# A change to a kernel

A Trainium2 kernel in raw Bass for eight cores. Each change is traced through the code before it is run; then its result is given, and at the end why.

## The inputs

From the reference program:

~~~python
D_MODEL = 2048
BATCH = 4
SEQ = 4096
DEPTH = 1
HEAD_DIM = 64
N_HEADS_SWA = 16
N_KV_SWA = 2
N_HEADS_FOX = 16
WINDOW = 128
BLOCK = 128
D_FF = 5632
CONV_WIDTH = 3
EPS = 1e-6
D_SWA = N_HEADS_SWA * HEAD_DIM
D_KV_SWA = N_KV_SWA * HEAD_DIM
D_FOX = N_HEADS_FOX * HEAD_DIM
D_MIX = D_SWA + D_FOX
D_IN = D_SWA + 2 * D_KV_SWA + 3 * D_FOX + N_HEADS_FOX
def setup_inputs(seed: int = 0) -> dict:
    key = jax.random.key(seed)
    ks = jax.random.split(key, 17)
    f32 = jnp.float32
    nrm = lambda k, shape, s: jax.random.normal(k, shape, f32) * s
    gain = lambda k, n: 1.0 + 0.05 * jax.random.normal(k, (DEPTH, n), f32)
    return {
        "x": jax.random.normal(ks[0], (BATCH, SEQ, D_MODEL), f32),
        "pre_mix_g": gain(ks[1], D_MODEL),
        "w_in": nrm(ks[2], (DEPTH, D_MODEL, D_IN), D_MODEL ** -0.5),
        "b_forget": 2.0 + 0.5 * jax.random.normal(ks[3], (DEPTH, N_HEADS_FOX), f32),
        "sinks": nrm(ks[4], (DEPTH, N_HEADS_SWA), 1.0),
        "grp_swa_g": gain(ks[5], D_SWA),
        "grp_fox_g": gain(ks[6], D_FOX),
        "w_out": nrm(ks[7], (DEPTH, D_MIX, D_MODEL), D_MIX ** -0.5),
        "post_mix_g": gain(ks[8], D_MODEL),
        "pre_ffn_g": gain(ks[9], D_MODEL),
        "w_up": nrm(ks[10], (DEPTH, D_MODEL, 2 * D_FF), D_MODEL ** -0.5),
        "conv_w": nrm(ks[11], (DEPTH, CONV_WIDTH, 2 * D_FF), CONV_WIDTH ** -0.5),
        "conv_b": nrm(ks[12], (DEPTH, 2 * D_FF), 0.02),
        "w_down": nrm(ks[13], (DEPTH, D_FF, D_MODEL), D_FF ** -0.5),
        "post_ffn_g": gain(ks[14], D_MODEL),
    }
~~~

## The kernel

This version passes the check below. Parts that the changes do not touch are left out, as marked.

~~~python
import numpy as np
from contextlib import ExitStack
import concourse.bass as bass
import concourse.mybir as mybir
from concourse.bass_utils import run_bass_kernel_spmd
F32 = mybir.dt.float32
BF16 = mybir.dt.bfloat16
AF = mybir.ActivationFunctionType
ALU = mybir.AluOpType
D = 2048
DIN = 4368
DFF = 5632
NH = 16
HD = 64
EPS = 1e-6
# ... lines 16 to 22 left out
def build_program():
    nc = bass.Bass("TRN2", target_bir_lowering=False)
    def din(name, shape):
        return nc.dram_tensor(name, list(shape), F32, kind="ExternalInput").ap()
    def scratch(name, shape, dt):
        return nc.dram_tensor(name, list(shape), dt, kind="Internal").ap()
# ... lines 29 to 32 left out
    w_out = din("w_out", [4, 128, 16, 512])
# ... lines 34 to 57 left out
    q_d = scratch("q_d", [8, 128, 2, NQ], BF16)
    qa_d = scratch("qa_d", [8, 128, NQ], BF16)
    ka_d = scratch("ka_d", [128, 8, 512], BF16)
    va_d = scratch("va_d", [8, 128, 4, 192], BF16)
# ... lines 62 to 67 stand in the diff
            return root.enter_context(nc.semaphore(name))
        BASE, END = 16512, 229344
        class Place:
            def __init__(self, start, stop):
                self.at, self.stop = start, stop
            def tile(self, name, shape, dt):
                size = (4 if dt == F32 else 2)
                for n in shape[1:]:
                    size *= n
                size = -(-size // 32) * 32
                assert self.at + size <= self.stop, (name, self.at, size, self.stop)
                t = nc.alloc_sbuf_tensor_at(name, list(shape), dt, offset=self.at)
                self.at += size
                return t
        def at(name, shape, dt, offset):
            return nc.alloc_sbuf_tensor_at(name, list(shape), dt, offset=offset)
        const = Place(BASE, END)
        identb = const.tile("identb", [128, 128], BF16)
        tri = const.tile("tri_s", [128, 128], BF16)
        onesb = const.tile("onesb", [128, 16], BF16)
        ggT = const.tile("ggT_s", [128, 16], F32)
        esink = const.tile("esink", [128, 8], F32)
        negb = const.tile("negb", [16, 1], F32)
        flag = const.tile("flag_s", [128, 2], F32)
        hm = const.tile("hm_s", [8, 1], F32)
        hone = const.tile("hone_s", [128, 8], F32)
        cwT = const.tile("cwT_s", [128, 2 * NFC, 3], F32)
        cbT = const.tile("cbT_s", [128, 2 * NFC], F32)
# ... lines 96 to 103 stand in the diff
        p = Place(C1, END)
        hTo = p.tile("hTo", [128, 16, NQ], BF16)
        hTx = p.tile("hTx", [128, 16, 2048], BF16)
        WX = p.at + 2 * 8192
# ... lines 108 to 126 left out
        t3 = p.tile("t3", [128, 3], BF16)
        tf = p.tile("tf", [128, 3], F32)
# ... lines 129 to 163 stand in the diff
        p = Place(X0, END)
        Wo = [p.tile(f"Wo{i}", [128, 16, 512], BF16) for i in range(4)]
        p = Place(A0 + 12320, END)
        mix = [p.tile(f"mix{i}", [128, D], F32) for i in range(4)]
        xs_m = [p.tile(f"xm{i}", [128, D], F32) for i in range(2)]
        h2 = [p.tile(f"h2{i}", [128, D], BF16) for i in range(2)]
# ... lines 170 to 175 stand in the diff
              + [at("Wd10", [128, 4, 512], BF16, X0 + 49216)])
        Wu = [at(f"Wu{i}", [128, 16, 2, 128], BF16, X0 + 16384 + 8192 * i) for i in range(3)]
        yt = [[at(f"yt{i}{j}", [128, 342], F32, X0 + 40960 + 1376 * (2 * i + j)) for j in range(2)] for i in range(3)]
        ev = [[at(f"ev{i}", [128, 512], F32, X0 + 40960 + 2048 * i) for i in range(3)]
# ... lines 180 to 186 left out
        x1l.append(p.tile("x1l1", [128, D], F32))
        ev.append([p.tile(f"ew{i}", [128, 512], F32) for i in range(6)])
        st = ExitStack()
        with st:
            bank = st.enter_context(nc.psum_tensor("bank", [128, 8, 512], F32))
# ... lines 192 to 195 left out
        const_in, constc_in, g_in, wc_in, sp_st, sp_in, fill_st, c_st = (
            sem(n) for n in ("const_in", "constc_in", "g_in", "wc_in", "sp_st", "sp_in", "fill_st", "c_st"))
        x_in = [sem(f"x_in{i}") for i in range(3)]
        w_in_s = [sem(f"w_in{i}") for i in range(3)]
        stg_st = [sem(f"stg_st{i}") for i in range(4)]
        vst_st = [sem(f"vst_st{i}") for i in range(2)]
        pe_tr, pe_mm, act_n, act_tr, act_ev, act_f, dve_n, dve_tr, dve_ev, dve_hb, dve_c = (
            sem(n) for n in ("pe_tr", "pe_mm", "act_n", "act_tr", "act_ev", "act_f", "dve_n", "dve_tr", "dve_ev",
                             "dve_hb", "dve_c"))
        kv_in = [[sem(f"kv_in{i}{j}") for j in range(4)] for i in range(2)]
        q_in = [sem(f"q_in{i}") for i in range(3)]
# ... lines 207 to 214 stand in the diff
        wu_in = [sem(f"wu_in{i}") for i in range(3)]
        wd_in = [sem(f"wd_in{i}") for i in range(11)]
        ev_st = [[sem(f"ev_st{i}") for i in range(5)], [sem(f"ew_st{i}") for i in range(6)]]
        pool_v, dve_neg = sem("pool_v"), sem("dve_neg")
# ... lines 219 to 226 stand in the diff
                             "pool_fin"))
        def end_stage(e, k):
            e.drain().then_inc(stage, 1)
            e.wait_ge(stage, 5 * (k + 1))
        QG = [(0, 412), (412, 412), (824, 412), (1236, 412), (1648, 408)]
# ... lines 232 to 239 left out
        jobs, prog_p = [], []
# ... lines 241 to 263 left out
                    add_job("v", j, t, b0)
        for kind in ("q", "qa"):
# ... lines 266 to 271 stand in the diff
            if j[0] == "v":
                return 4 + j[1]
# ... lines 274 to 279 left out
        def job_engine(n):
            if jobs[n][0] == "f":
                return "act"
            return "act" if n % 2 == 1 and jobs[n][0][0] != "c" else "dve"
# ... lines 284 to 306 left out
        units, unit_job, jobs_a = [], [], []
        last_u = {}
# ... lines 309 to 324 left out
        def job_of(u):
            return ("x" if u[0] == "d" else u[0], u[1], u[2])
        for n, u in enumerate(units):
            last_u[job_of(u)] = n
        aseq = []
# ... lines 330 to 337 left out
        n_v = tally([n for k, n in aseq if k == "V"])
        fin_a = [job_of(units[n]) for k, n in aseq if k == "V" and n == last_u[job_of(units[n])]]
# ... lines 340 to 349 left out
        n_mul = tally([n for n, u in enumerate(units) if u[0] in "wh"])
        last_s = {}
# ... lines 352 to 357 stand in the diff
        H_TILES = [0, 1, 2, 3, 4, 5, 7]
        def block_rows(s):
            return 8 if s == 4 else 128
        def block_place(s):
            n = s if s < 4 else s - 1
            return n // 4, n % 4
        prog_f, pend = [], []
        def emit(atom):
            prog_f.append(atom)
            for item in pend:
                item[0] -= 1
            while pend and min(i[0] for i in pend) <= 0:
                k = min(range(len(pend)), key=lambda q: (pend[q][0], q))
                prog_f.append(pend.pop(k)[1])
        def finish(s, lag_b, lag_t):
# ... lines 373 to 379 stand in the diff
                for nt in range(4):
                    for s in blocks:
                        emit(("op", s, nt))
# ... lines 383 to 416 left out
        prods, f_bank, f_prev, ring = [], {}, {}, 0
        in_bank = [None] * 8
        def use(key, b):
            prods.append(key)
# ... lines 421 to 428 stand in the diff
                for tb in range(8):
# ... lines 430 to 432 left out
        n_pf = tally(prods)
# ... lines 434 to 439 left out
        n_up = tally([a for a in prog_f if a[0] == "up"])
        n_dn = tally([k for k in prods if k[0] == "dn"])
        n_fn = tally([a[1:] for a in prog_f if a[0] == "fin"])
        n_x = tally([s for s in range(17)])
# ... lines 444 to 451 stand in the diff
                e.wait_ge(dve_p, n_op0[key[:3]])
            elif key[0] == "tr" and key[2] == 0:
                e.wait_ge(dve_ft, n_tr[key[1]])
            elif key[0] == "tr":
                e.wait_ge(act_ft, n_tr[key[1]])
            elif key[0] == "up":
                e.wait_ge(dve_y, n_y[key])
            else:
                e.wait_ge(dve_dn, n_dn[key])
# ... lines 461 to 554 left out
        def o_pair(j):
            b = 4 + 2 * obank[j]
            return bank[:, b, :], bank[:, b + 1, :]
# ... lines 558 to 603 left out
        def pe_values(e, n):
# ... lines 605 to 625 left out
            else:
                e.wait_ge(dve_m, n_mul[n])
                for hd, O in enumerate((OA, OB)):
# ... lines 629 to 632 left out
                    for ii in range(4):
                        for k in range(2):
                            c0 = 224 + 4 * ii + 2 * k
                            x = e.matmul(O[:, 8 + 2 * ii:10 + 2 * ii], lhsT=Va[:, ii, k, v], rhs=P[:, hd, c0:c0 + 2],
                                         start=(k == 0), stop=(k == 1))
            x.then_inc(pe_v, 1)
        def pe_a(e):
# ... lines 640 to 674 stand in the diff
                    s = a[1]
                    r = block_rows(s)
                    e.wait_ge(dve_h2, n_b[s])
                    for half in range(2):
                        key = a + (half,)
                        wait_f_evicted(e, f_prev[key])
# ... lines 681 to 685 left out
                elif a[0] == "up":
                    _, ps, fc, g = a
# ... lines 688 to 693 left out
                    for part in range(2):
                        key = a + (part,)
                        wait_f_evicted(e, f_prev[key])
                        B = bank[:, f_bank[key], :]
# ... lines 698 to 742 left out
        def act_p_stage(e):
            act_norm_p(e, 0)
            act_norm_p(e, 1)
            for a in prog_p:
# ... lines 747 to 756 left out
                elif a[0] == "job" and job_engine(a[1]) == "act":
# ... lines 758 to 780 left out
                    else:
# ... lines 782 to 785 left out
                        e.activation(out=stg[s][:, 0:w], in_=B[:, 0:w], func=AF.Copy,
                                     scale=0.125 if j[0][0] == "q" else 1.0).then_inc(act_ev, 1)
        def act_a_stage(e):
# ... lines 789 to 791 left out
            for n, u in enumerate(units):
# ... lines 793 to 797 left out
                if n >= 4:
                    e.wait_ge(pe_v, n_v[n - 4])
                S = s_pair(n)
                if kind in "xd":
                    c0 = b * 128 if kind == "d" else 0
                    e.activation(out=Pt[n % 4][:, :, c0:512], in_=S[:, :, c0:512], func=AF.Exp).then_inc(act_e, 1)
                else:
                    if n_mul[n] >= 2:
                        e.wait_ge(dve_m, n_mul[n] - 1)
                    if kind == "w":
                        e.activation(out=eta[:], in_=S, func=AF.Exp).then_inc(act_e, 1)
# ... lines 809 to 816 stand in the diff
            def gelu(a):
                n = n_up[a] - 1
# ... lines 819 to 829 stand in the diff
                    r = block_rows(s)
                    col = 32 if s == 4 else 2 * (s if s < 4 else s - 1)
                    x = n_x[s] - 1
                    e.wait_ge(pe_f, n_pf[a + (0,)])
                    if nt == 0 and x >= 4:
                        e.wait_ge(dve_h2, n_b[s - 4])
                        e.wait_ge(x1_st[x % 4], 16 * n_x1(s - 4))
                    e.activation(out=mix[x % 4][0:r, nt * 512:(nt + 1) * 512], in_=bank[0:r, f_bank[a + (0,)], :],
                                 func=AF.Identity, scale=rr[0:r, col:col + 1]).then_inc(act_p, 1)
                elif a[0] in ("a", "b"):
# ... lines 840 to 848 left out
                    e.activation(out=junk2[0:r, :], in_=mix[x % 4][0:r, :], func=AF.Square,
                                 accum_out=sth[0:r, k:k + 1])
                    act_root(e, sth[0:r, k:k + 1], sth[0:r, k + 1:k + 2], 1.0 / D, act_q)
                elif a[0] == "tr":
# ... lines 853 to 855 left out
                    T = tbank[:, f_bank[a + (1,)], :, :]
# ... lines 857 to 925 left out
        def dve_p_stage(e):
# ... lines 927 to 929 left out
            for a in prog_p:
# ... lines 931 to 950 left out
                elif a[0] == "ca":
                    e.wait_ge(sp_in, 16)
                    e.wait_ge(pool_z, 1)
                    e.tensor_tensor_scan(out=cs[:], data0=spc[:], data1=zc[:], initial=0.0, op0=ALU.add, op1=ALU.add)
                    e.drain()
                    dve_split(e, cs[:, 511:512], [t3[:, q:q + 1] for q in range(3)], tf[:, 0:1])
                    e.drain().then_inc(dve_c, 1)
                elif job_engine(a[1]) == "dve":
                    n = a[1]
                    j = jobs[n]
                    B = bank[:, n % 6, :]
                    e.wait_ge(pe_mm, n + 1)
                    if j[0] == "c1":
                        e.tensor_copy(out=tf[:], in_=B[:, 0:3]).then_inc(dve_ev, 1)
# ... lines 965 to 979 left out
                    elif j[0] in ("va", "v"):
# ... lines 981 to 986 left out
                        e.tensor_copy(out=vst[s][:].rearrange("p b (k d) -> p b k d", d=64)[:, b0:4, 0:3:2, :],
                                      in_=B[:, b0 * 128:512].rearrange("p (b k d) -> p b k d", k=2, d=64)).then_inc(dve_ev, 1)
                    else:
                        s = (n_stg[n] - 1) % 4
                        if n_stg[n] > 4:
                            e.wait_ge(stg_st[s], stg_dmas[stg_order[n_stg[n] - 5]])
# ... lines 993 to 1033 stand in the diff
            vp = Va[:, :, 0:2, :].rearrange("p s b c -> p s (b c)")
            vx0, vx1 = (vx[:, q, :, :, :].rearrange("p s b c -> p s (b c)") for q in range(2))
            e.tensor_scalar(out=kp, in0=kx[:, 0, :, :], scalar1=flag[:, 0:1], scalar2=None, op0=ALU.mult)
            e.tensor_scalar(out=vp, in0=vx0, scalar1=flag[:, 0:1], scalar2=None, op0=ALU.mult)
            e.drain()
            e.scalar_tensor_tensor(out=kp[:, 1:4, :], in0=kx[:, 1, 1:4, :], scalar=flag[:, 1:2], in1=kp[:, 1:4, :],
                                   op0=ALU.mult, op1=ALU.add)
# ... lines 1041 to 1070 stand in the diff
            def product(a):
                _, ps, fc, g = a
                n = n_up[a] - 1
                e.wait_ge(act_g, n + 1)
                if ps == 0 and fc == 6 and g == 0:
                    for q in range(4):
                        e.wait_ge(x1_st[q], 64)
                    e.wait_ge(act_ft, 17)
                e.drain()
# ... lines 1080 to 1086 stand in the diff
                elif a[0] == "op":
                    _, s, nt = a
                    r = block_rows(s)
                    col = 33 if s == 4 else 2 * (s if s < 4 else s - 1) + 1
                    e.wait_ge(act_p, n_op0[a])
                    e.wait_ge(pe_f, n_pf[a + (1,)])
# ... lines 1093 to 1117 left out
                elif a[0] == "tr":
                    s = a[1]
                    e.wait_ge(pe_f, n_pf[a + (0,)])
                    T = tbank[:, f_bank[a + (0,)], :, :]
# ... lines 1122 to 1208 left out
        def pool_p_stage(e):
# ... lines 1210 to 1215 left out
            for a in prog_p:
# ... lines 1217 to 1219 left out
                elif a[0] == "hb":
                    e.wait_ge(dve_n, NB_P)
# ... lines 1222 to 1227 stand in the diff
                        if n_val % 4 == 0:
                            m, hd = n_val // 8, n_val // 4 % 2
                            e.wait_ge(pe_mm, a[1])
                            for r0, r1_ in ((64, 67), (70, 128)):
# ... lines 1232 to 1240 left out
        def pool_a_stage(e):
            for q in qas + qah:
                e.memset(q[64:128, 0, :], 0.0)
# ... lines 1244 to 1278 stand in the diff
                    e.wait_ge(xm_in[s % 2], 16 * (s // 2 + 1))
                    e.tensor_tensor(out=mix[s % 4][0:r, :], in0=mix[s % 4][0:r, :], in1=xs_m[s % 2][0:r, :],
                                    op=ALU.add).then_inc(pool_x1, 1)
                elif a[0] == "wofree":
                    if a[1] in (1, 2):
                        e.wait_ge(pe_f, n_pf[("op", 16, a[1], 1)])
                    for u in {1: (0, 1), 2: (2,)}.get(a[1], ()):
                        load_up(u)
                elif a[0] == "up":
                    _, ps, fc, g = a
# ... lines 1289 to 1291 left out
                elif a[0] == "wd0":
                    _, ps, k = a
# ... lines 1294 to 1296 left out
                elif a[0] == "dn":
                    _, ps, nt = a
# ... lines 1299 to 1326 left out
        def gpsimd(e):
            e.dma_start(out=identb[:], in_=ident_d[:, :]).then_inc(constc_in, 16)
            e.dma_start(out=Wc[:], in_=wc_d).then_inc(wc_in, 16)
            for dst, src in ((tri, tri_d), (selm, selm_d), (selh, selh_d)):
                e.dma_start(out=dst[:], in_=src[:, :]).then_inc(constc_in, 16)
# ... lines 1332 to 1339 left out
            pool_f_stage(e)
# ... lines 1341 to 1346 stand in the diff
            load_x(1)
            load_x(2)
            for dst, src in ((ggT[:], ggT_d[:, :]), (esink[:], sinkT_d[:, :]), (negb[:], b_forget[:, :]),
                             (flag[:], flag_d[:, :]), (hm[:], hm_d[:, :]), (hone[:], hone_d[:, :]),
                             (cwT[:], cwT_d.rearrange("p (c k) -> p c k", k=3)), (cbT[:], cbT_d[:, :])):
                e.dma_start(out=dst, in_=src).then_inc(const_in, 16)
            e.wait_ge(dve_n, 1)
            load_x(3)
            for a in prog_p:
# ... lines 1356 to 1360 left out
                elif a[0] == "hb":
                    e.wait_ge(sp_st, 16 * 8)
# ... lines 1363 to 1368 stand in the diff
                    if j[0] == "f":
# ... lines 1370 to 1387 left out
                    else:
# ... lines 1389 to 1398 left out
                        else:
# ... lines 1400 to 1403 left out
                            elif j[0] == "qa":
                                c0 = QG[j[2]][0]
                                e.dma_start(out=qa_d[j[1], :, c0:c0 + w], in_=stg[s][:, 0:w]).then_inc(stg_st[s], 16)
                            else:
                                for hd in range(2):
                                    if j[0] == "k":
                                        dst = k_d[j[1], j[2], 0:64, hd, :]
                                    else:
# ... lines 1412 to 1417 stand in the diff
                e.wait_ge(vst_st[s], vst_total[s])
            e.wait_ge(c_st, 16 * n_c)
        def sync_a_stage(e):
            def load_pair(m):
                if m >= 2:
                    e.wait_ge(pe_v, last_v_of_pair[m - 2])
                    e.wait_ge(dve_m, max(n_mul[n] for n in n_mul if units[n][1] == m - 2))
# ... lines 1425 to 1457 left out
            for m in range(8):
# ... lines 1459 to 1465 left out
                    load_pair(m + 1)
# ... lines 1467 to 1472 stand in the diff
                    src = xh_d[:, :]
                else:
                    i, tb = block_place(s)
                    r0 = 2 * i * 512 + tb * 128
                    src = xx[r0:r0 + 128, :]
# ... lines 1478 to 1483 stand in the diff
                if a[0] == "a":
                    s = a[1]
                    e.wait_ge(pool_x1, n_a[s])
                    if s != 4:
                        i, tb = block_place(s)
                        r0 = i * 512 + tb * 128
                        e.dma_start(out=x1_d[r0:r0 + 128, :], in_=mix[s % 4][:]).then_inc(x1_st[s % 4], 16)
                    if s + 2 < 17:
                        load_xm(s + 2)
                elif a[0] in ("dn", "dl"):
# ... lines 1494 to 1497 left out
                    for tb in (range(8) if a[0] == "dn" else [a[1]]):
                        k = n_dn[("dn", ps, nt, tb)] - 1
                        e.wait_ge(dve_dn, k + 1)
                        r0 = ps * 1024 + tb * 128
# ... lines 1502 to 1504 left out
                elif a[0] == "fl":
                    _, ps, tb = a
# ... lines 1507 to 1567 left out
        before = g[2 * i] - 1
# ... lines 1569 to 1595 left out
    w_out = np.asarray(inputs["w_out"], np.float32)[0]
    w_out = np.concatenate([w_out[:1024].reshape(16, 64, D)[swa].reshape(1024, D), w_out[1024:]], axis=0)
# ... lines 1598 to 1608 left out
    al = np.zeros((8, 128, 2, 256), np.float32)
    for m in range(8):
        for hd in range(2):
# ... lines 1612 to 1642 left out
        m["hone"] = np.tile(1.0 - hm.T, (128, 1))
# ... lines 1644 to 1654 left out
~~~

## The check

Each version is built for the chip and then run in the instruction-level simulator with its race detector on. The run must end, and the outputs must be finite and agree with the reference within bounds. A version can fail by a data race, a semaphore race, a deadlock, NaN or inf, wrong values, a read of memory that it has not written, or a refusal by the build. The simulator fills memory that was never written with NaN and refuses most reads of bytes that still belong to an earlier tile.

## Change 1, to the kernel above

~~~diff
--- before.py
+++ after.py
@@ -62,6 +62,7 @@
     sp_d = scratch("sp_d", [16, 4096], F32)
     x1_d = scratch("x1_d", [T_OWN, D], F32)
     y_d = scratch("y_d", [T_OWN, D], F32)
+    wo_d = scratch("wo_d", [4, 128, 16, 512], BF16)
     root = ExitStack()
     with root:
         def sem(name):
@@ -96,8 +97,6 @@
         st3 = const.tile("st3", [128, 24], F32)
         ssd = const.tile("ssd", [128, 64], F32)
         onh = const.tile("onh", [128, 16, 8], BF16)
-        sqh = const.tile("sqh", [128, 16], F32)
-        sqhb = const.tile("sqhb", [128, 16], BF16)
         sth = const.tile("sth", [128, 16], F32)
         rr = const.tile("rr", [128, 34], F32)
         C1 = const.at
@@ -129,35 +128,32 @@
         off = p.tile("off", [128, 1], F32)
         h6 = p.tile("h6", [128, 6], BF16)
         nh6 = p.tile("nh6", [128, 6], BF16)
+        wof = [p.tile(f"wof{i}", [128, 2, 512], F32) for i in range(2)]
+        wob = [p.tile(f"wob{i}", [128, 2, 512], BF16) for i in range(3)]
         p = Place(C1, END)
         on2 = [p.tile(f"on{i}", [128, 16, 1028], BF16) for i in range(2)]
         X0 = p.at
         X1 = X0 + 53312
         A0 = X1
         p = Place(X0, END)
-        Kb = [None, None]
-        Vb = [None, None]
+        Kb, Vb, al, qh, qah = [], [], [], [], []
         for i in range(2):
-            Kb[i] = p.tile(f"Kb{i}", [128, 8, 2, 512], BF16)
-            Vb[i] = p.tile(f"Vb{i}", [128, 32, 192], BF16)
+            if i == 1:
+                p.at = X0 + 32768
+            Kb.append(p.tile(f"Kb{i}", [128, 8, 2, 512], BF16))
+            Vb.append(p.tile(f"Vb{i}", [128, 32, 192], BF16))
+            al.append(p.tile(f"al{i}", [128, 2, 256], F32))
+            qh.append(p.tile(f"qh{i}", [128, 2, 8], BF16))
+            qah.append(p.tile(f"qah{i}", [128, 2, 8], BF16))
         qs = [p.tile(f"qs{i}", [128, 2, 512], BF16) for i in range(3)]
         qas = [p.tile(f"qas{i}", [128, 2, 512], BF16) for i in range(2)]
-        qh = [p.tile(f"qh{i}", [128, 2, 8], BF16) for i in range(2)]
-        qah = [p.tile(f"qah{i}", [128, 2, 8], BF16) for i in range(2)]
-        al = [p.tile(f"al{i}", [128, 2, 256], F32) for i in range(2)]
         Pt = [p.tile(f"Pt{i}", [128, 2, 512], BF16) for i in range(4)]
         Ka = p.tile("Ka", [128, 4, 768], BF16)
         Va = p.tile("Va", [128, 4, 6, 192], BF16)
         eta = p.tile("eta", [128, 2, 512], F32)
-        ocA = p.tile("ocA", [128, 512], F32)
-        ocB = p.tile("ocB", [128, 512], F32)
-        Rt = p.tile("Rt", [128, 512], F32)
-        ot = [p.tile(f"ot{i}", [128, 512], F32) for i in range(2)]
-        sqt = p.tile("sqt", [128, 512], F32)
-        assert p.at <= A0 + 61472
-        p = Place(A0 + 61472, END)
-        sqb = p.tile("sqb", [128, 2, 2048], BF16)
-        sqacc = p.tile("sqacc", [128, 2, 2048], F32)
+        ocA = [p.tile(f"ocA{i}", [128, 512], F32) for i in range(2)]
+        ocB = [p.tile(f"ocB{i}", [128, 512], F32) for i in range(2)]
+        Rt = [p.tile(f"Rt{i}", [128, 512], F32) for i in range(2)]
         p = Place(C1 + 32896, X0)
         kx = p.tile("kx", [128, 2, 4, 256], BF16)
         vx = p.tile("vx", [128, 2, 4, 2, 192], BF16)
@@ -170,6 +166,8 @@
         gpost = p.tile("gpost", [128, D], F32)
         gpre2 = p.tile("gpre2", [128, D], F32)
         junk2 = p.tile("junk2", [128, D], BF16)
+        gj = at("gj", [128, 128], F32, END - 512)
+        assert p.at <= END - 512
         aT = at("aT", [128, NFC, 1026], BF16, A0)
         assert A0 + NFC * 1026 * 2 <= END
         Wd = ([at(f"Wd{i}", [128, 4, 512], BF16, X0 + 4096 * i) for i in range(10)]
@@ -207,8 +205,10 @@
         qa_in = [sem(f"qa_in{i}") for i in range(2)]
         pr_in = [sem(f"pr_in{i}") for i in range(2)]
         sw_in, pool_z, dve_bl = sem("sw_in"), sem("pool_z"), sem("dve_bl")
-        pe_s, pe_v, act_e, act_al, dve_m, dve_oc, dve_o, pool_sq, sq_done = (
-            sem(n) for n in ("pe_s", "pe_v", "act_e", "act_al", "dve_m", "dve_oc", "dve_o", "pool_sq", "sq_done"))
+        pe_s, pe_v, act_e, act_al, dve_m, dve_oc, pool_wo = (
+            sem(n) for n in ("pe_s", "pe_v", "act_e", "act_al", "dve_m", "dve_oc", "pool_wo"))
+        wof_in = [sem(f"wof_in{i}") for i in range(2)]
+        wob_st = [sem(f"wob_st{i}") for i in range(3)]
         wo_in = [sem(f"wo_in{i}") for i in range(4)]
         xm_in = [sem(f"xm_in{i}") for i in range(2)]
         x1_st = [sem(f"x1_st{i}") for i in range(4)]
@@ -219,8 +219,8 @@
         yl_in = [sem(f"yl_in{i}") for i in range(2)]
         x1l_in = [sem(f"x1l_in{i}") for i in range(2)]
         out_st = [sem(f"out_st{i}") for i in range(2)]
-        pe_f, pe_wd, act_r, dve_r, act_p, dve_p, act_q, dve_x1, pool_x1, dve_h2, act_ft, dve_ft = (
-            sem(n) for n in ("pe_f", "pe_wd", "act_r", "dve_r", "act_p", "dve_p", "act_q", "dve_x1", "pool_x1",
+        pe_f, pe_wd, act_r, dve_r, dve_g, act_p, dve_p, act_q, dve_x1, pool_x1, dve_h2, act_ft, dve_ft = (
+            sem(n) for n in ("pe_f", "pe_wd", "act_r", "dve_r", "dve_g", "act_p", "dve_p", "act_q", "dve_x1", "pool_x1",
                              "dve_h2", "act_ft", "dve_ft"))
         act_y, dve_y, act_g, dve_a, dve_dn, act_sq, dve_ss, act_fs, dve_fin, pool_fin = (
             sem(n) for n in ("act_y", "dve_y", "act_g", "dve_a", "dve_dn", "act_sq", "dve_ss", "act_fs", "dve_fin",
@@ -266,6 +266,9 @@
             for m in range(8):
                 for g in range(5):
                     add_job(kind, m, g)
+                    n = (kind == "qa") * 40 + m * 5 + g
+                    if n % 2 == 1 and n // 2 < 32:
+                        prog_p.append(("wo", n // 2))
         def w_index(j):
             if j[0] == "k":
                 return j[1] // 2
@@ -352,6 +355,47 @@
         for n, u in enumerate(units):
             last_s[job_of(u)] = n
         last_v_of_pair = {m: max(n_v[n] for n, u in enumerate(units) if u[1] == m) for m in range(8)}
+        steps = {("V", n): s for s, (k, n) in enumerate(aseq)}
+        now_s, s_at, v_at = 0, {}, {}
+        for k, n in aseq:
+            if k == "S":
+                s_at[n] = now_s
+                now_s += 1
+            else:
+                v_at[n] = now_s
+        ready = [(s_at[n] + 1.7, 0, ("mul", n), 1.3) for n in sorted(n_mul)]
+        parts = []
+        for j in fin_a:
+            t0 = v_at[last_u[j]] + 0.6
+            small = j[0] == "h"
+            parts.append([(t0, ("copy", j), 0.4 if small else 1.4), (t0, ("shift", j), 0.5 if small else 1.0)]
+                         + [(t0, ("recip", j, q), 0.3 if small else 0.8) for q in range(1 if small else 4)]
+                         + [(t0, ("out", j), 0.8 if small else 1.3)])
+        dve_order, clock, k_mul, heads = [], 0.0, 0, 0
+        left = [list(x) for x in parts]
+        copied = 0
+        while k_mul < len(ready) or heads < len(left):
+            pick = []
+            if k_mul < len(ready):
+                pick.append((max(clock, ready[k_mul][0]), 0, "mul"))
+            if copied < len(left) and copied < heads + 2:
+                pick.append((max(clock, left[copied][0][0]), 1, "copy"))
+            if heads < copied:
+                pick.append((max(clock, left[heads][0][0]), 2, "part"))
+            t, _, what = min(pick)
+            if what == "mul":
+                dve_order.append(ready[k_mul][2])
+                clock = t + ready[k_mul][3]
+                k_mul += 1
+            else:
+                q = copied if what == "copy" else heads
+                item = left[q].pop(0)
+                dve_order.append(item[1])
+                clock = t + item[2]
+                if what == "copy":
+                    copied += 1
+                elif not left[q]:
+                    heads += 1
         first_of_pair = {}
         for n, u in enumerate(units):
             first_of_pair.setdefault(u[1], n)
@@ -373,7 +417,9 @@
             prog_f.append(("a", s))
             pend.append([lag_b, ("b", s)])
             pend.append([lag_t, ("tr", s)])
-        emit(("ss",))
+        for s in range(17):
+            emit(("gr", s))
+        prog_f.append(("rr",))
         for tile in range(4):
             blocks = [0, 1, 2, 3] if tile == 0 else [4 * tile + 1 + k for k in range(4)]
             if tile in (0, 3):
@@ -421,8 +467,8 @@
             f_bank[key], f_prev[key] = b, in_bank[b]
             in_bank[b] = key
         for a in prog_f:
-            if a[0] in ("ss", "op", "tr", "up"):
-                for part in range(1 if a[0] == "ss" else 2):
+            if a[0] in ("gr", "op", "tr", "up"):
+                for part in range(1 if a[0] == "gr" else 2):
                     use(a + (part,), ring % 4 * 2 + part)
                 ring += 1
             elif a[0] == "dn":
@@ -444,8 +490,8 @@
         def wait_f_evicted(e, key):
             if key is None:
                 return
-            if key[0] == "ss":
-                e.wait_ge(act_r, 1)
+            if key[0] == "gr":
+                e.wait_ge(dve_g, key[1] + 1)
             elif key[0] == "op" and key[3] == 0:
                 e.wait_ge(act_p, n_op0[key[:3]])
             elif key[0] == "op":
@@ -640,35 +686,34 @@
             e.wait_ge(pool_z, 2)
             for k, n in aseq:
                 pe_scores(e, n) if k == "S" else pe_values(e, n)
+        def block_tokens(s, c):
+            if s == 4:
+                return onh[:, c, :]
+            i, tb = block_place(s)
+            c0 = (i % 2) * 514 + 2 + tb * 128
+            return on2[i // 2][:, c, c0:c0 + 128]
         def pe_f_stage(e):
             for a in prog_f:
-                if a[0] == "ss":
-                    key = ("ss", 0)
-                    e.wait_ge(sq_done, 3)
-                    B = bank[:, f_bank[key], :]
-                    for n in range(16):
-                        for g in range(2):
-                            e.matmul(B[:, 2 * n + g:2 * n + g + 1], lhsT=sqb[:, g, n * 128:(n + 1) * 128],
-                                     rhs=onesb[:, 0:1], start=True, stop=True)
+                if a[0] == "gr":
+                    s = a[1]
+                    r = block_rows(s)
+                    key = a + (0,)
+                    wait_f_evicted(e, f_prev[key])
                     for g in range(2):
-                        x = e.matmul(B[0:8, 32 + g:33 + g], lhsT=sqhb[:, (1 - g) * 8:(2 - g) * 8], rhs=onesb[:, 0:1],
-                                     start=True, stop=True)
+                        for c in range(8 * g, 8 * g + 8):
+                            src = block_tokens(s, c)
+                            x = e.matmul(bank[0:r, f_bank[key], 128 * g:128 * g + r], lhsT=src, rhs=src,
+                                         start=(c % 8 == 0), stop=(c % 8 == 7))
                     x.then_inc(pe_f, 1)
                 elif a[0] == "op":
                     _, s, nt = a
-                    i, tb = block_place(s)
                     e.wait_ge(wo_in[nt], 16)
                     for g in range(2):
                         key = a + (g,)
                         wait_f_evicted(e, f_prev[key])
                         B = bank[:, f_bank[key], :]
                         for c in range(8 * g, 8 * g + 8):
-                            if s == 4:
-                                src = onh[:, c, :]
-                            else:
-                                c0 = (i % 2) * 514 + 2 + tb * 128
-                                src = on2[i // 2][:, c, c0:c0 + 128]
-                            x = e.matmul(B[0:block_rows(s), :], lhsT=src, rhs=Wo[nt][:, c, :],
+                            x = e.matmul(B[0:block_rows(s), :], lhsT=block_tokens(s, c), rhs=Wo[nt][:, c, :],
                                          start=(c % 8 == 0), stop=(c % 8 == 7))
                         x.then_inc(pe_f, 1)
                 elif a[0] == "tr":
@@ -809,8 +854,6 @@
                     else:
                         e.activation(out=Pt[n % 4][:, :, 0:224], in_=S[:, :, 0:224], func=AF.Exp)
                         e.activation(out=eta[:, :, 0:16], in_=S[:, :, 224:240], func=AF.Exp).then_inc(act_e, 1)
-            e.wait_ge(pool_sq, len(fin_a))
-            e.activation(out=sqb[:, 0, :], in_=sqacc[:, 0, :], func=AF.Copy).then_inc(sq_done, 1)
         def act_f_stage(e):
             y_all = [k for k in prog_f if k[0] == "up"]
             q_count = 0
@@ -819,11 +862,10 @@
                 e.wait_ge(dve_y, 2 * n + 2)
                 e.activation(out=yt[n % 3][0][:], in_=yt[n % 3][0][:], func=AF.Gelu_apprx_tanh).then_inc(act_g, 1)
             for a in prog_f:
-                if a[0] == "ss":
-                    e.wait_ge(pe_f, n_pf[("ss", 0)])
-                    B = bank[:, f_bank[("ss", 0)], :]
-                    e.activation(out=rr[:, 0:32], in_=B[:, 0:32], func=AF.Sqrt, scale=1.0 / 1024, bias=EPS)
-                    e.activation(out=rr[0:8, 32:34], in_=B[0:8, 32:34], func=AF.Sqrt, scale=1.0 / 1024, bias=EPS).then_inc(act_r, 1)
+                if a[0] == "rr":
+                    e.wait_ge(dve_g, 17)
+                    e.activation(out=rr[:, 0:32], in_=rr[:, 0:32], func=AF.Sqrt, scale=1.0 / 1024, bias=EPS)
+                    e.activation(out=rr[0:8, 32:34], in_=rr[0:8, 32:34], func=AF.Sqrt, scale=1.0 / 1024, bias=EPS).then_inc(act_r, 1)
                     e.wait_ge(dve_r, 1)
                 elif a[0] == "op":
                     _, s, nt = a
@@ -993,41 +1035,41 @@
                         w = job_width(j)
                         e.tensor_scalar(out=stg[s][:, 0:w], in0=B[:, 0:w], scalar1=0.125 if j[0][0] == "q" else 1.0,
                                         scalar2=None, op0=ALU.mult).then_inc(dve_ev, 1)
-        def dve_finalize(e, j):
+        def dve_finalize(e, part, j, q):
             kind, m, i = j
             k = n_fin[j] - 1
             w = 16 if kind == "h" else 512
-            OA, OB = o_pair(j)
-            e.wait_ge(pe_v, n_v[last_u[j]])
+            A, B, R = ocA[k % 2], ocB[k % 2], Rt[k % 2]
             e.drain()
-            e.tensor_copy(out=ocA[:, 0:w], in_=OA[:, 0:w])
-            e.tensor_copy(out=ocB[:, 0:w], in_=OB[:, 0:w]).then_inc(dve_oc, 1)
-            e.drain()
-            for r0, r1_, src in ((0, 64, ocA[64:128, :]), (64, 128, ocB[0:64, :])):
-                if kind == "x":
-                    e.tensor_copy(out=Rt[r0:r1_, 0:w], in_=src[:, 0:w])
-                else:
+            if part == "copy":
+                OA, OB = o_pair(j)
+                e.wait_ge(pe_v, n_v[last_u[j]])
+                e.tensor_copy(out=A[:, 0:w], in_=OA[:, 0:w])
+                e.tensor_copy(out=B[:, 0:w], in_=OB[:, 0:w]).then_inc(dve_oc, 1)
+            elif part == "shift":
+                for r0, r1_, src in ((0, 64, A[64:128, :]), (64, 128, B[0:64, :])):
+                    if kind == "x":
+                        e.tensor_copy(out=R[r0:r1_, 0:w], in_=src[:, 0:w])
+                    else:
+                        if kind == "h":
+                            e.tensor_tensor(out=R[r0:r1_, 0:8], in0=src[:, 0:8], in1=hone[r0:r1_, :], op=ALU.add)
+                        c0 = 8 if kind == "h" else 0
+                        e.tensor_scalar(out=R[r0:r1_, c0:w], in0=src[:, c0:w], scalar1=esink[r0:r1_, m:m + 1], scalar2=None,
+                                        op0=ALU.add)
+            elif part == "recip":
+                c0, c1 = (0, w) if kind == "h" else (q * 128, q * 128 + 128)
+                e.reciprocal(out=R[:, c0:c1], in_=R[:, c0:c1])
+            else:
+                for r0, r1_, src in ((0, 64, A), (64, 128, B)):
                     if kind == "h":
-                        e.tensor_tensor(out=Rt[r0:r1_, 0:8], in0=src[:, 0:8], in1=hone[r0:r1_, :], op=ALU.add)
-                    c0 = 8 if kind == "h" else 0
-                    e.tensor_scalar(out=Rt[r0:r1_, c0:w], in0=src[:, c0:w], scalar1=esink[r0:r1_, m:m + 1], scalar2=None,
-                                    op0=ALU.add)
-            e.drain()
-            e.reciprocal(out=Rt[:, 0:w], in_=Rt[:, 0:w])
-            e.drain()
-            o = ot[k % 2]
-            if k >= 2:
-                e.wait_ge(pool_sq, k - 1)
-            e.tensor_tensor(out=o[0:64, 0:w], in0=ocA[0:64, 0:w], in1=Rt[0:64, 0:w], op=ALU.mult)
-            e.tensor_tensor(out=o[64:128, 0:w], in0=ocB[64:128, 0:w], in1=Rt[64:128, 0:w], op=ALU.mult).then_inc(dve_o, 1)
-            e.drain()
-            if kind == "h":
-                e.tensor_scalar(out=onh[:, 8 + m, :], in0=o[:, 0:8], scalar1=ggT[:, 8 + m:9 + m], scalar2=None, op0=ALU.mult)
-                e.tensor_scalar(out=onh[:, m, :], in0=o[:, 8:16], scalar1=ggT[:, m:m + 1], scalar2=None, op0=ALU.mult)
-            else:
-                c = m + (8 if kind == "x" else 0)
-                c0 = (i % 2) * 514 + 2
-                e.tensor_scalar(out=on2[i // 2][:, c, c0:c0 + 512], in0=o[:], scalar1=ggT[:, c:c + 1], scalar2=None, op0=ALU.mult)
+                        for c, c0 in ((8 + m, 0), (m, 8)):
+                            e.tensor_tensor(out=onh[r0:r1_, c, :], in0=src[r0:r1_, c0:c0 + 8], in1=R[r0:r1_, c0:c0 + 8],
+                                            op=ALU.mult)
+                    else:
+                        c = m + (8 if kind == "x" else 0)
+                        c0 = (i % 2) * 514 + 2
+                        e.tensor_tensor(out=on2[i // 2][r0:r1_, c, c0:c0 + 512], in0=src[r0:r1_, :], in1=R[r0:r1_, :],
+                                        op=ALU.mult)
         def dve_a_stage(e):
             e.wait_ge(sw_in, 16 * 6)
             kp = Ka[:, :, 0:256]
@@ -1041,30 +1083,27 @@
             e.scalar_tensor_tensor(out=vp[:, 1:4, :], in0=vx1[:, 1:4, :], scalar=flag[:, 1:2], in1=vp[:, 1:4, :],
                                    op0=ALU.mult, op1=ALU.add)
             e.drain().then_inc(dve_bl, 1)
-            for k, n in aseq:
+            for item in dve_order:
+                if item[0] != "mul":
+                    dve_finalize(e, item[0], item[1], item[2] if item[0] == "recip" else 0)
+                    continue
+                n = item[1]
                 kind, m, i, t, b = units[n]
-                if k == "S" and kind in "wh":
-                    E = al[m % 2]
-                    e.wait_ge(act_al, m + 2)
-                    e.wait_ge(act_e, n + 1)
-                    P = Pt[n % 4]
+                E = al[m % 2]
+                e.wait_ge(act_al, m + 2)
+                e.wait_ge(act_e, n + 1)
+                P = Pt[n % 4]
+                for hd in range(2):
                     if kind == "w":
-                        for hd in range(2):
-                            x = e.tensor_tensor(out=P[:, hd, :].rearrange("p (q c) -> p q c", c=256),
-                                                in0=eta[:, hd, :].rearrange("p (q c) -> p q c", c=256),
-                                                in1=E[:, hd:hd + 1, :].broadcast_to([128, 2, 256]), op=ALU.mult)
+                        x = e.tensor_tensor(out=P[:, hd, :].rearrange("p (q c) -> p q c", c=256),
+                                            in0=eta[:, hd, :].rearrange("p (q c) -> p q c", c=256),
+                                            in1=E[:, hd:hd + 1, :].broadcast_to([128, 2, 256]), op=ALU.mult)
                     else:
-                        for hd in range(2):
-                            for ii in range(4):
-                                x = e.tensor_tensor(out=P[:, hd, 224 + 4 * ii:228 + 4 * ii].rearrange("p (k t) -> p k t", t=2),
-                                                    in0=eta[:, hd, 4 * ii:4 * ii + 4].rearrange("p (k t) -> p k t", t=2),
-                                                    in1=E[:, hd, :].rearrange("p (k t) -> p k t", t=128)[:, :, 126:128], op=ALU.mult)
-                    x.then_inc(dve_m, 1)
-                elif k == "V" and n == last_u[job_of(units[n])]:
-                    dve_finalize(e, job_of(units[n]))
-            e.wait_ge(pool_sq, len(fin_a))
-            e.tensor_copy(out=sqb[:, 1, :], in_=sqacc[:, 1, :]).then_inc(sq_done, 1)
-            e.tensor_copy(out=sqhb[:], in_=sqh[:]).then_inc(sq_done, 1)
+                        for ii in range(4):
+                            x = e.tensor_tensor(out=P[:, hd, 224 + 4 * ii:228 + 4 * ii].rearrange("p (k t) -> p k t", t=2),
+                                                in0=eta[:, hd, 4 * ii:4 * ii + 4].rearrange("p (k t) -> p k t", t=2),
+                                                in1=E[:, hd, :].rearrange("p (k t) -> p k t", t=128)[:, :, 126:128], op=ALU.mult)
+                x.then_inc(dve_m, 1)
         def dve_f_stage(e):
             y_all = [k for k in prog_f if k[0] == "up"]
             e.wait_ge(g_in, 16 * 3)
@@ -1080,7 +1119,18 @@
                 e.tensor_tensor(out=aT[:, fc, g * 342:g * 342 + 342], in0=yt[n % 3][0][:], in1=yt[n % 3][1][:],
                                 op=ALU.mult).then_inc(dve_a, 1)
             for a in prog_f:
-                if a[0] == "ss":
+                if a[0] == "gr":
+                    s = a[1]
+                    r = block_rows(s)
+                    col = 32 if s == 4 else 2 * (s if s < 4 else s - 1)
+                    e.wait_ge(pe_f, n_pf[a + (0,)])
+                    for g in range(2):
+                        e.drain()
+                        x = e.scalar_tensor_tensor(out=gj[0:r, 0:r], in0=bank[0:r, f_bank[a + (0,)], 128 * g:128 * g + r],
+                                                   scalar=1.0, in1=identb[0:r, 0:r], op0=ALU.mult, op1=ALU.mult,
+                                                   accum_out=rr[0:r, col + g:col + g + 1])
+                    x.then_inc(dve_g, 1)
+                elif a[0] == "rr":
                     e.wait_ge(act_r, 1)
                     e.reciprocal(out=rr[:, 0:32], in_=rr[:, 0:32])
                     e.reciprocal(out=rr[0:8, 32:34], in_=rr[0:8, 32:34]).then_inc(dve_r, 1)
@@ -1222,6 +1272,17 @@
                     e.wait_ge(pe_tr, 2 * NB_P)
                     e.memset(zc[:], 0.0)
                     e.drain().then_inc(pool_z, 1)
+                elif a[0] == "wo":
+                    i = a[1]
+                    e.wait_ge(wof_in[i % 2], 16 * (i // 2 + 1))
+                    if i >= 3:
+                        e.wait_ge(wob_st[i % 3], 16 * (i // 3))
+                    for k in range(2):
+                        c = (i % 8) * 2 + k
+                        x = e.tensor_scalar(out=wob[i % 3][:, k, :], in0=wof[i % 2][:, k, :], scalar1=ggT[:, c:c + 1],
+                                            scalar2=None, op0=ALU.mult)
+                        e.drain()
+                    e.drain().then_inc(pool_wo, 1)
                 elif a[0] == "job":
                     w = w_index(jobs[a[1]])
                     if jobs[a[1]][0] == "v":
@@ -1244,35 +1305,14 @@
                 e.drain()
                 e.memset(q[0:64, 1, :], 0.0)
                 e.drain()
-            e.memset(sqacc[:], 0.0)
-            e.drain()
-            e.memset(sqh[:], 0.0)
             e.drain().then_inc(pool_z, 1)
-            wo0 = False
-            for k, j in enumerate(fin_a):
-                kind, m, i = j
-                o = ot[k % 2]
-                w = 16 if kind == "h" else 512
-                e.wait_ge(dve_o, k + 1)
-                e.tensor_tensor(out=sqt[:, 0:w], in0=o[:, 0:w], in1=o[:, 0:w], op=ALU.mult)
-                e.drain()
-                dst = sqh[:] if kind == "h" else sqacc[:, 1 if kind == "x" else 0, i * 512:(i + 1) * 512]
-                e.tensor_tensor(out=dst, in0=dst, in1=sqt[:, 0:w], op=ALU.add)
-                e.drain().then_inc(pool_sq, 1)
-                if m == 7 and not wo0:
-                    wo0 = True
-                    e.wait_ge(pe_v, last_v_of_pair[6])
-                    e.dma_start(out=Wo[0][:], in_=w_out[0]).then_inc(wo_in[0], 16)
         def pool_f_stage(e):
             def load_up(u):
                 e.dma_start(out=Wu[u % 3][:], in_=w_up[u % NFC]).then_inc(wu_in[u % 3], 16)
             def load_down(p):
                 e.dma_start(out=Wd[wd_slot(p)][:], in_=w_down[p % 44 // 11, p % 11]).then_inc(wd_in[wd_slot(p)], 16)
             for a in prog_f:
-                if a[0] == "ss":
-                    for nt in range(1, 4):
-                        e.dma_start(out=Wo[nt][:], in_=w_out[nt]).then_inc(wo_in[nt], 16)
-                elif a[0] == "a":
+                if a[0] == "a":
                     s = a[1]
                     r = block_rows(s)
                     e.wait_ge(dve_x1, n_a[s])
@@ -1341,6 +1381,10 @@
         def sync_p_stage(e):
             def load_x(b):
                 e.dma_start(out=xs_p[b % 3][:], in_=xx[b * 128:(b + 1) * 128, :]).then_inc(x_in[b % 3], 16)
+            def load_wo(i):
+                e.dma_start(out=wof[i % 2][:], in_=w_out[i // 8, :, (i % 8) * 2:(i % 8) * 2 + 2, :]).then_inc(wof_in[i % 2], 16)
+            def store_wo(i):
+                e.dma_start(out=wo_d[i // 8, :, (i % 8) * 2:(i % 8) * 2 + 2, :], in_=wob[i % 3][:]).then_inc(wob_st[i % 3], 16)
             n_c = 0
             load_x(0)
             e.dma_start(out=gpre[:], in_=g_pre.broadcast_to([128, D])).then_inc(g_in, 16)
@@ -1363,6 +1407,15 @@
                     e.wait_ge(dve_n, NB_P)
                     e.wait_ge(pe_tr, 2 * NB_P)
                     e.dma_start(out=spc[:], in_=sp_d.rearrange("h (t c) -> (h t) c", c=512)).then_inc(sp_in, 16)
+                elif a[0] == "wo":
+                    i = a[1]
+                    if i == 0:
+                        load_wo(0)
+                    else:
+                        e.wait_ge(pool_wo, i)
+                        store_wo(i - 1)
+                    if i + 1 < 32:
+                        load_wo(i + 1)
                 elif a[0] == "job":
                     n = a[1]
                     j = jobs[n]
@@ -1412,6 +1465,10 @@
                                         c0 = QG[j[2]][0]
                                         dst = q_d[j[1], 0:64, hd, c0:c0 + w]
                                     e.dma_start(out=dst, in_=stg[s][hd * 64:(hd + 1) * 64, 0:w]).then_inc(stg_st[s], 16)
+            e.wait_ge(pool_wo, 32)
+            store_wo(31)
+            for s in range(3):
+                e.wait_ge(wob_st[s], 16 * len([i for i in range(32) if i % 3 == s]))
             for s in range(4):
                 e.wait_ge(stg_st[s], stg_total[s])
             for s in range(2):
@@ -1467,6 +1524,10 @@
                 load_qa(4 * m + 2)
                 load_q(4 * m + 3)
                 load_qa(4 * m + 3)
+            e.wait_ge(pe_v, last_v_of_pair[6])
+            e.wait_ge(dve_m, max(n_mul[n] for n in n_mul if units[n][1] == 6))
+            for nt in range(2):
+                e.dma_start(out=Wo[nt][:], in_=wo_d[nt]).then_inc(wo_in[nt], 16)
         def sync_f_stage(e):
             def load_xm(s):
                 if s == 4:
@@ -1478,6 +1539,8 @@
                 e.dma_start(out=xs_m[s % 2][0:block_rows(s), :], in_=src).then_inc(xm_in[s % 2], 16)
             for dst, src in ((gpost, g_post), (gpre2, g_pre2)):
                 e.dma_start(out=dst[:], in_=src.broadcast_to([128, D])).then_inc(g_in, 16)
+            for nt in range(2, 4):
+                e.dma_start(out=Wo[nt][:], in_=wo_d[nt]).then_inc(wo_in[nt], 16)
             load_xm(0)
             load_xm(1)
             for a in prog_f:
~~~

### Trace

1. Hunks in order.
- `wo_d`: DRAM scratch in bf16.
- Const tiles `sqh`/`sqhb` dropped.
- P stage gains `wof` (2 × 4096 B) and `wob` (3 × 2048 B).
- A stage: pair buffers regrouped, slot 1 at X0+32768; `ocA`, `ocB`, `Rt` doubled; `ot` and sq tiles dropped.
- `gj` at END-512.
- Semaphores: `pool_wo`, `wof_in`, `wob_st`, `dve_g` in; `dve_o`, `pool_sq`, `sq_done` out.
- `prog_p` gains `("wo", 0..31)`.
- `dve_order` built by a small cost model.
- `ss` becomes 17 `gr` plus `rr`, on PE, ACT and DVE.
- `dve_finalize` split into parts.
- Pool scales `w_out` by `ggT`; sync loads, stores and reloads it.

2. A-stage space. Constants sum to 3008 B: C1 = 19520, X0 = 19520+65792 = 85312. A pair slot is 16384+12288+2048+32+32 = 30784, under 32768. Slot 1 ends at X0+63552. The rest (6144+4096+8192+6144+9216+4096+12288) ends at X0+113728 = 199040. Fits.

3. F-stage space. A0 = 138624, so `mix` starts at 150944. Adding 32768+16384+8192+8192+8192+4096 gives 228768, and END-512 = 228832, so the assert holds by 64 B. `aT` ends at 228912, 80 B into `gj`. Both are written by DVE, `gj` only in the `gr` atoms, with `e.drain()` before each `product` write. Closed. The P-stage total cannot be formed, as its other tiles are left out.

4. Does the early `Wo` load overwrite live data? `Wo[0]` and `Wo[1]` cover X0..X0+32768, which is slot 0, last used by pair 6. Sync waits `pe_v` for `last_v_of_pair[6]` and `dve_m` for its last multiply, which covers K, V, the q halo tiles and `al[0]`. `Wo[2]` and `Wo[3]` load after the stage barrier.

5. `wof`/`wob` ring. Trip 0: load 0, load 1. Trip 1: wait `pool_wo` 1, store 0, load 2 into slot 0, which Pool has read. Middle trip 16: wait 16, store 15, load 17 into slot 1. Trip 31: wait 31, store 30; after the loop, wait 32, store 31. Pool at i=3 waits `wob_st[0]` >= 16, from store 0. Slot totals are 11, 11, 10, and sync waits for them all. `w_out` stays F32 into an F32 tile and `wob` is bf16 into bf16, so no casting DMA on sync. The ring is sound.

6. Gram values. `gr` sums c 0..7 into columns 0..127 and 8..15 from 128. The groups run one after another, so the second start clears bits only after the first has finished. The identity product with `accum_out` gives the diagonal, columns `col`, `col+1`. ACT waits `dve_g` 17 and `op` uses the same columns. The gain is moved from `on2` to rows of `w_out` with the same c and p. Halo: c = 8+m takes columns 0..7, c = m takes 8..15, as before. One PSUM operand per DVE instruction is legal.

7. `dve_finalize` slots. Copy k needs `copied < heads + 2`, so head k-2 has ended before `ocA[k % 2]` is reused, and each part begins with a drain. Could a copy precede a multiply its own V needs? A multiply is ready at s+1.7 and a copy at v+0.6. With a lag of one S or more the multiply comes first. Only the very last unit (N+0.7 against N+0.6) could invert, and `units` and `aseq` are left out, so this stays open as a small risk.

8. Who else walks `prog_p`? Each engine does. ACT guards with `elif a[0] == "job" and job_engine(a[1]) == "act"`. Pool and sync have new `wo` branches. DVE has `elif a[0] == "ca":` followed by `elif job_engine(a[1]) == "dve": n = a[1]`, with no test of `a[0]`, and no hunk touches that function. Does a `("wo", i)` atom fall into it? Branches above `ca` are left out, but they predate the `wo` kind, and a skip of all unknown kinds would have to sit before `ca` while letting `ca` and `job` through. The printed chain reads as one where every other kind is named and the job is last.

9. Following it. For `("wo", i)`, `job_engine(i)` is "act" for "f" jobs and for odd non-"c" jobs; for even jobs that are not "f" it is "dve". `add_job` for k, v and f precedes the q kinds as the w indices and `hb` suggest, so jobs 0..31 are old ones. Even i up to 30 then repeat an old eviction: `B = bank[:, n % 6, :]` is read after `e.wait_ge(pe_mm, n + 1)`, met long ago. Taking i = 30 as an example, that is bank 0, while the current job number is past 60 and PE may be writing bank 0 for a newer job. Nothing orders that read with the PE write. The Trainium skill's PSUM page calls two engines on one bank and quadrant a collision.

10. The same replay writes `stg[s]` or `vst[s]` after a wait on an old store count. A newer store DMA may still be reading that staging slot, or the other evicting engine may be writing it. It also fires an extra `dve_ev`, so from then on counted waits on `dve_ev` by PE and sync pass early: PE may overwrite a bank before its eviction, and sync may store a slot before DVE fills it. Its waits are already satisfied, so nothing hangs here.

11. The `ggT` read on Pool: loaded under `const_in` early; no wait of Pool itself on it is printed. Sync's `sp_st` chain through the "f" evictions probably orders it, as ACT needs `negb`.

12. Weighing. Data flow, space and rings hold. The DVE loop's unguarded last branch catches the new atoms in the first stage, on every schedule, well before the step 7 doubt could matter. The first symptom should be an unordered access to a bank or staging slot; wrong values would only follow. The forecast is a data race, unless a line left out filters `wo` on DVE.

Verdict before the run: it fails with a data race (chance of passing: 14 in 100).

### Result

The version failed with a semaphore race.

~~~text
SemaphoreRace: DVE (I-32837) waits for semaphore $117 stg_st2 >= 576, which can be met by SP (I-39857) (incremented it to 560), SP (I-39858) (incremented it to 576) and also by SP (I-39858) (incremented it to 576), SP (I-39875) (incremented it to 592): on hardware the wait may pass after either.
~~~

## Trying a fix

Steps 8 to 10 found it: `("wo", i)` reaches DVE's unguarded last branch, and replayed even jobs add `dve_ev` counts. SP's wait for an eviction then passes early, so store I-39875 (to 592) is not ordered behind DVE I-32837's wait for 576, meant for I-39857 and I-39858.

~~~diff
--- before.py
+++ after.py
@@ -998,5 +998,5 @@
                     dve_split(e, cs[:, 511:512], [t3[:, q:q + 1] for q in range(3)], tf[:, 0:1])
                     e.drain().then_inc(dve_c, 1)
-                elif job_engine(a[1]) == "dve":
+                elif a[0] == "job" and job_engine(a[1]) == "dve":
                     n = a[1]
                     j = jobs[n]
~~~

With the guard, DVE skips `wo` atoms, and `dve_ev` again counts only the evictions for which the other engines wait, as before the change. The patch adds no count or space. ACT, Pool and sync test the kind in print; PE's loop is left out and could hide the same slip. The order of the last multiply and copy, the early `Wo` loads and the 17 Gram atoms have not been reached yet, so a later fault remains possible. Chance of passing: 70 in 100.

The patched version passed the check.

The pass confirms that the missing kind test was the fault, and that nothing later in the change fails the check; the patched version was not run on a chip. The patch cures the fault: the DVE replays are gone, and every Gram, `dve_order` and `w_out` hunk stays. It gives up nothing, since no `wo` atom has work on DVE. The forecast's doubt about PE's left-out loop did not become a failure.

## Why change 1 failed

A counted wait holds only if the increments that can meet it stand for the events that it counts. An eviction's `dve_ev` must therefore come once per DVE job, and the kind test keeps it so. Before the change no atom that reached DVE's last branch was of a foreign kind, so the branch needed no test.

The wait for 576 counts 36 stores on slot 2. A replayed job is one of 0 to 31 and, at 7 earlier uses and 2 printed stores each, would ask for at most 224. So the reported wait is likely a genuine later job's. SP's own wait on `dve_ev` stands in lines left out, so the step from the extra counts to the early store rests on the message and on the pass of the patch.

A chip would be harmed: replays overwrite `stg[s]`, and SP can store stale data. The Trainium skill's DMA page adds that when two DMAs in flight share one semaphore, the later one's early engine completions can fill the count before the earlier data has landed. The harm itself is not run.

The trace in hindsight. Steps 8 to 10 reached the cause; step 12 ranked its symptoms wrongly. It says "The first symptom should be an unordered access to a bank or staging slot". Step 10 had already said that "counted waits on `dve_ev` by PE and sync pass early", but did not carry this one step further. An early SP store adds 16 to `stg_st[s]` while DVE still waits in `e.wait_ge(stg_st[s], stg_dmas[stg_order[n_stg[n] - 5]])`. That is a wait that different increments can meet, visible in the printed wait beside SP's `.then_inc(stg_st[s], 16)`.

Step 9's PE and DVE overlap on bank 0 is possible but was not reported. The doubt in step 7 about the last multiply is also in the patched version, whose `dve_order` is unchanged; it passed the check, so the doubt did not become a failure there. The byte sums in steps 2 and 3 recount correctly.

To carry over. When a new kind of atom is added to a program list that several engines walk, check each engine's last branch for a test of the kind. If one catches the atom, follow its extra increment through to every wait that it can release, and to the increments that follow that wait.
